# Reordering of ScalarE work in the MoBA attention stretch between the key/value projections and the gate projection

A Trainium2 kernel in Tile, reviewed for correctness before it was run.

## The reference

~~~python
import jax, jax.numpy as jnp
from jax import lax
import numpy as np
D_MODEL = 1024
BATCH = 1
SEQ = 256
DEPTH = 1
MIX_WIDTH = D_MODEL
RET_WIDTH = MIX_WIDTH // 2
MOBA_WIDTH = MIX_WIDTH - RET_WIDTH
HEAD_DIM = 128
RET_HEADS = RET_WIDTH // HEAD_DIM
MOBA_HEADS = MOBA_WIDTH // HEAD_DIM
RET_CHUNK = 128
MOBA_BLOCK = 256
MOBA_TOPK = 3
MOBA_QCHUNK = 32
D_FF = -(-8 * D_MODEL // (3 * 256)) * 256
IN_COLS = 4 * RET_WIDTH + 3 * MOBA_WIDTH
IN_SPLITS = (RET_WIDTH, 2 * RET_WIDTH, 3 * RET_WIDTH, 4 * RET_WIDTH,
             4 * RET_WIDTH + MOBA_WIDTH, 4 * RET_WIDTH + 2 * MOBA_WIDTH)
N_ADA = 6
DEEPNORM_ALPHA = (2 * DEPTH) ** 0.25
DEEPNORM_BETA = (8 * DEPTH) ** -0.25
LN_EPS = 1e-5
kernel_name = "hybrid_retention_moba_adaln_deepnorm"
def layer_norm(x, w=None, b=None):
    xf = x.astype(jnp.float32)
    mu = jnp.mean(xf, axis=-1, keepdims=True)
    var = jnp.mean(jnp.square(xf - mu), axis=-1, keepdims=True)
    y = (xf - mu) * lax.rsqrt(var + LN_EPS)
    if w is not None:
        y = y * w.astype(jnp.float32) + b.astype(jnp.float32)
    return y.astype(x.dtype)
def retention(q, k, v, g):
    B, T, H, d = q.shape
    C = RET_CHUNK
    N = T // C
    lg = jnp.log(1.0 - 2.0 ** (-5.0 - jnp.arange(H, dtype=jnp.float32)))
    pos = jnp.arange(C, dtype=jnp.float32)
    rel = pos[:, None] - pos[None, :]
    intra_decay = jnp.where(rel >= 0, jnp.exp(jnp.maximum(rel, 0.0)[None] * lg[:, None, None]), 0.0)
    q_decay = jnp.exp((pos + 1.0)[None] * lg[:, None])
    k_decay = jnp.exp((C - 1.0 - pos)[None] * lg[:, None])
    chunk_decay = jnp.exp(C * lg)
    def chunks(a):
        return a.reshape(B, N, C, H, d).transpose(0, 3, 1, 2, 4)
    qc, kc, vc = chunks(q), chunks(k * (d ** -0.5)), chunks(v)
    s = jnp.einsum('bhncd,bhnsd->bhncs', qc, kc) * intra_decay[:, None]
    intra = jnp.einsum('bhncs,bhnsd->bhncd', s, vc)
    kv = jnp.einsum('bhnsd,bhnse->nbhde', kc * k_decay[:, None, :, None], vc)
    def step(state, kv_n):
        return chunk_decay[:, None, None] * state + kv_n, state
    _, prev = lax.scan(step, jnp.zeros(kv.shape[1:], kv.dtype), kv)
    inter = jnp.einsum('bhncd,nbhde->bhnce', qc * q_decay[:, None, :, None], prev)
    y = (intra + inter).transpose(0, 2, 3, 1, 4).reshape(B, T, H, d)
    y = layer_norm(y).reshape(B, T, H * d)
    return jax.nn.silu(g) * y
def moba_attention(q, k, v):
    B, T, H, d = q.shape
    L = MOBA_BLOCK
    NB = -(-T // L)
    Tp = NB * L
    QC = MOBA_QCHUNK
    K_SEL = min(MOBA_TOPK, NB - 1)
    scale = d ** -0.5
    slopes = 2.0 ** (-8.0 * (jnp.arange(H, dtype=jnp.float32) + 1.0) / H)
    q = q.transpose(0, 2, 1, 3)
    pad = ((0, 0), (0, 0), (0, Tp - T), (0, 0))
    k = jnp.pad(k.transpose(0, 2, 1, 3), pad)
    v = jnp.pad(v.transpose(0, 2, 1, 3), pad)
    k_blocks = k.reshape(B, H, NB, L, d)
    v_blocks = v.reshape(B, H, NB, L, d)
    k_mean = jnp.mean(k_blocks, axis=3)
    bi = jnp.arange(B)[:, None, None, None]
    hi = jnp.arange(H)[None, :, None, None]
    offs = jnp.arange(L)
    def chunk(i):
        t0 = i * QC
        blk = t0 // L
        t = t0 + jnp.arange(QC)
        q_c = lax.dynamic_slice_in_dim(q, t0, QC, axis=2)
        k_own = lax.dynamic_slice_in_dim(k, blk * L, L, axis=2)
        v_own = lax.dynamic_slice_in_dim(v, blk * L, L, axis=2)
        dist_own = (t[:, None] - (blk * L + offs)[None, :]).astype(jnp.float32)
        s_own = (jnp.einsum('bhqd,bhsd->bhqs', q_c, k_own).astype(jnp.float32) * scale
                 - slopes[:, None, None] * dist_own)
        s_own = jnp.where(dist_own >= 0, s_own, -jnp.inf)
        if K_SEL > 0:
            gate = jnp.einsum('bhqd,bhnd->bhqn', q_c, k_mean).astype(jnp.float32)
            gate = jnp.where(jnp.arange(NB) < blk, gate, -jnp.inf)
            _, idx = lax.top_k(gate, K_SEL)
            k_sel = k_blocks[bi, hi, idx]
            v_sel = v_blocks[bi, hi, idx]
            dist_sel = (t[:, None, None] - (idx[..., None] * L + offs)).astype(jnp.float32)
            s_sel = (jnp.einsum('bhqd,bhqksd->bhqks', q_c, k_sel).astype(jnp.float32) * scale
                     - slopes[:, None, None, None] * dist_sel)
            valid = (jnp.arange(K_SEL) < blk)[:, None]
            s_sel = jnp.where(valid, s_sel, -jnp.inf).reshape(B, H, QC, K_SEL * L)
            p = jax.nn.softmax(jnp.concatenate([s_sel, s_own], axis=-1), axis=-1).astype(v.dtype)
            p_sel = p[..., :K_SEL * L].reshape(B, H, QC, K_SEL, L)
            p_own = p[..., K_SEL * L:]
            out = (jnp.einsum('bhqks,bhqksd->bhqd', p_sel, v_sel)
                   + jnp.einsum('bhqs,bhsd->bhqd', p_own, v_own))
        else:
            p_own = jax.nn.softmax(s_own, axis=-1).astype(v.dtype)
            out = jnp.einsum('bhqs,bhsd->bhqd', p_own, v_own)
        return out
    out = lax.map(chunk, jnp.arange(T // QC))
    return out.transpose(1, 0, 3, 2, 4).reshape(B, T, H * d)
def setup_inputs(seed: int = 0) -> dict:
    key = jax.random.key(seed)
    ks = jax.random.split(key, 12)
    f32 = jnp.float32
    x = jax.random.normal(ks[0], (BATCH, SEQ, D_MODEL), f32)
    c = jax.random.normal(ks[1], (BATCH, D_MODEL), f32)
    w_ada = jax.random.normal(ks[2], (DEPTH, D_MODEL, N_ADA * D_MODEL), f32) * D_MODEL ** -0.5
    b_ada = 0.02 * jax.random.normal(ks[3], (DEPTH, N_ADA * D_MODEL), f32)
    col_scale = jnp.concatenate([
        jnp.ones((2 * RET_WIDTH,), f32), jnp.full((RET_WIDTH,), DEEPNORM_BETA, f32),
        jnp.ones((RET_WIDTH + 2 * MOBA_WIDTH,), f32), jnp.full((MOBA_WIDTH,), DEEPNORM_BETA, f32)])
    w_in = jax.random.normal(ks[4], (DEPTH, D_MODEL, IN_COLS), f32) * D_MODEL ** -0.5 * col_scale
    w_out = jax.random.normal(ks[5], (DEPTH, MIX_WIDTH, D_MODEL), f32) * MIX_WIDTH ** -0.5 * DEEPNORM_BETA
    ln1_w = 1.0 + 0.02 * jax.random.normal(ks[6], (DEPTH, D_MODEL), f32)
    ln1_b = 0.02 * jax.random.normal(ks[7], (DEPTH, D_MODEL), f32)
    w_ffn_in = jax.random.normal(ks[8], (DEPTH, D_MODEL, 2 * D_FF), f32) * D_MODEL ** -0.5
    w_ffn_out = jax.random.normal(ks[9], (DEPTH, D_FF, D_MODEL), f32) * D_FF ** -0.5 * DEEPNORM_BETA
    ln2_w = 1.0 + 0.02 * jax.random.normal(ks[10], (DEPTH, D_MODEL), f32)
    ln2_b = 0.02 * jax.random.normal(ks[11], (DEPTH, D_MODEL), f32)
    return {"x": x, "c": c, "w_ada": w_ada, "b_ada": b_ada, "w_in": w_in, "w_out": w_out,
            "ln1_w": ln1_w, "ln1_b": ln1_b, "w_ffn_in": w_ffn_in, "w_ffn_out": w_ffn_out,
            "ln2_w": ln2_w, "ln2_b": ln2_b}
def reference(x, c, w_ada, b_ada, w_in, w_out, ln1_w, ln1_b, w_ffn_in, w_ffn_out, ln2_w, ln2_b):
    B, T, _ = x.shape
    for l in range(DEPTH):
        mod = jax.nn.silu(c) @ w_ada[l] + b_ada[l]
        sh1, sc1, g1, sh2, sc2, g2 = [m[:, None, :] for m in jnp.split(mod, N_ADA, axis=-1)]
        h = layer_norm(x) * (1.0 + sc1) + sh1
        proj = h @ w_in[l]
        rq, rk, rv, rg, mq, mk, mv = jnp.split(proj, IN_SPLITS, axis=-1)
        y_ret = retention(rq.reshape(B, T, RET_HEADS, HEAD_DIM), rk.reshape(B, T, RET_HEADS, HEAD_DIM),
                          rv.reshape(B, T, RET_HEADS, HEAD_DIM), rg)
        y_moba = moba_attention(mq.reshape(B, T, MOBA_HEADS, HEAD_DIM), mk.reshape(B, T, MOBA_HEADS, HEAD_DIM),
                                mv.reshape(B, T, MOBA_HEADS, HEAD_DIM))
        mix = jnp.concatenate([y_ret, y_moba], axis=-1) @ w_out[l]
        x = layer_norm(DEEPNORM_ALPHA * x + g1 * mix, ln1_w[l], ln1_b[l])
        h = layer_norm(x) * (1.0 + sc2) + sh2
        gate, up = jnp.split(h @ w_ffn_in[l], 2, axis=-1)
        ffn = (jax.nn.silu(gate) * up) @ w_ffn_out[l]
        x = layer_norm(DEEPNORM_ALPHA * x + g2 * ffn, ln2_w[l], ln2_b[l])
    return x
_drawn_inputs = setup_inputs
def setup_inputs(seed=0):
    import zlib
    import numpy as np
    out = dict(_drawn_inputs(seed))
    spreads = {}
    factors = {'b_ada': 2.897, 'ln1_b': 2.787, 'ln2_w': 2.902, 'ln2_b': 2.83}
    for name, (base, spread) in spreads.items():
        noise = np.random.default_rng([zlib.crc32(name.encode()), seed]).standard_normal(out[name].shape)
        drawn = base * np.exp(spread * noise) if base else spread * noise
        out[name] = __import__('jax').numpy.asarray(drawn.astype(out[name].dtype))
    for name, factor in factors.items():
        out[name] = (out[name] * factor).astype(out[name].dtype)
    return out
~~~

## The kernel before

This version passed the check below.

~~~python
from contextlib import ExitStack
import numpy as np
import concourse.bass as bass
import concourse.tile as tile
from concourse import mybir
from concourse.masks import make_identity
from concourse._compat import with_exitstack
F32 = mybir.dt.float32
F32R = mybir.dt.float32r
AF = mybir.ActivationFunctionType
ALU = mybir.AluOpType
AX = mybir.AxisListType
T = 256
D = 1024
HD = 128
NH = 4
P = 128
KT = D // P
D_FF = 2816
NBLK = D_FF // 256
DEFER = NBLK - 4
ALPHA = 2.0 ** 0.25
SCALE = HD ** -0.5
EPS = 1e-5
MASKED = -1.0e30
@with_exitstack
def tile_decoder_layer(ctx: ExitStack, tc: tile.TileContext, x, c, b_ada, ln_rows, ada_u, wa_u, wb_u, wo_u,
                       fi_u, fo_u, decay, dist, out):
    nc = tc.nc
    cst = ctx.enter_context(tc.tile_pool(name="cst", bufs=1))
    wp = ctx.enter_context(tc.tile_pool(name="wp", bufs=4))
    sp = ctx.enter_context(tc.tile_pool(name="sp", bufs=2))
    st = ctx.enter_context(tc.tile_pool(name="st", bufs=4))
    dp = ctx.enter_context(tc.tile_pool(name="dp", bufs=1, space=bass.MemoryType.DRAM))
    pp = ctx.enter_context(tc.tile_pool(name="pp", bufs=2, space=bass.MemoryType.PSUM))
    def bank(name, tag):
        return pp.tile([P, 512], F32, tag=tag, name=name, bufs=4 if tag == "mm" else 2)
    def row4(name, dt=F32):
        return sp.tile([P, D], dt, tag="t4", name=name, bufs=17)
    def cols4(name, n, dt=F32):
        ts = [row4(f"{name}{i}", dt).rearrange("p (k t) -> p k t", k=4) for i in range(n)]
        return ts
    crow = cst.tile([1, D], F32, name="crow")
    nc.scalar.dma_start(crow, c)
    brow = cst.tile([48, P], F32, name="brow")
    nc.scalar.dma_start(brow, b_ada)
    nc.scalar.preload_act_table(AF.Silu)
    ones = cst.tile([1, P], F32, name="ones")
    nc.gpsimd.memset(ones, 1.0)
    ident = cst.tile([P, P], F32, name="ident")
    make_identity(nc, ident)
    mhalf = cst.tile([P, 4], F32, name="mhalf")
    nc.gpsimd.memset(mhalf, -0.5)
    xs = [cst.tile([P, D], F32, name=f"x{t}") for t in range(2)]
    for t in range(2):
        nc.sync.dma_start(xs[t], x[t * P:(t + 1) * P, :])
    bada = cst.tile([P, 24, 2], F32, name="bada")
    def load(src, name, n=1):
        s = wp.tile([P, 2048], F32, tag="ws", bufs=6, name=f"s_{name}")
        for i in range(n):
            cs = slice(i * 2048 // n, (i + 1) * 2048 // n)
            nc.sync.dma_start(s[:, cs], src[:, cs])
        return s
    class Stream:
        def __init__(self, items, depth):
            self.items, self.tiles, self.free = list(items), {}, depth
            self.fill()
        def fill(self):
            while self.items and (callable(self.items[0]) or self.free):
                item = self.items.pop(0)
                if callable(item):
                    item()
                    continue
                name, src, n = item
                self.tiles[name] = load(src, name, n)
                self.free -= 1
        def drop(self):
            self.free += 1
            self.fill()
        def __getitem__(self, name):
            return self.tiles[name]
    def parts_of(name):
        return (wp.tile([P, 2048], F32R, tag="whi", name=f"h_{name}"),
                wp.tile([P, 2048], F32R, tag="wlo", name=f"l_{name}"))
    def split_hi(w, s, pieces=range(2)):
        for i in pieces:
            cs = slice(i * D, (i + 1) * D)
            nc.scalar.copy(w[0][:, cs], s[:, cs])
    def split_lo(w, s, pieces=range(2)):
        for i in pieces:
            cs = slice(i * D, (i + 1) * D)
            nc.vector.tensor_tensor(w[1][:, cs], s[:, cs], w[0][:, cs].bitcast(F32), ALU.subtract)
    def split(s, name):
        w = parts_of(name)
        split_hi(w, s)
        split_lo(w, s)
        return w
    def mm3(o, a, b, first, last, check=True):
        nc.tensor.matmul(o, a[0], b[0], start=first, stop=False, skip_group_check=not check)
        nc.tensor.matmul(o, a[0], b[1], start=False, stop=False, skip_group_check=not check)
        nc.tensor.matmul(o, a[1], b[0], start=False, stop=last, skip_group_check=not check)
    def silu_rows(dst, row):
        for h in range(2):
            cs = slice(h * 512, (h + 1) * 512)
            ps = bank("ps_b", "sm")
            nc.tensor.matmul(ps, ones, row[:, cs], start=True, stop=True)
            nc.scalar.activation(dst[:, cs], ps, AF.Silu)
    def keep_warm(n):
        ps = bank("ps_w", "at")
        nc.tensor.matmul(ps[:, 0:n], ident, xs[0][:, 0:n], start=True, stop=True)
    def gate_row(i, u0):
        ps = bank("ps_r", "sm")
        nc.tensor.transpose(ps[0:8, 0:P], mod[:, u0:u0 + 4, :].rearrange("p u j -> p (u j)"), ident)
        row = st.tile([8, P], F32, tag="row", name=f"row{i}", bufs=2)
        nc.scalar.copy(row, ps[0:8, 0:P])
        nc.scalar.dma_start(gates[i].rearrange("o (k m) -> (o k) m", m=P), row)
    def rstd_of(mv, n, name):
        r = st.tile([P, 4], F32, tag="rstd", name=f"r_{name}")
        v = st.tile([P, 4], F32, tag="veps", name=f"v_{name}")
        nc.vector.tensor_scalar_add(v[:, :n], mv[:, :, 1], EPS)
        nc.gpsimd.tensor_tensor(r[:, :n], v[:, :n], mhalf[:, :n], ALU.pow)
        return r
    def stats(a, name):
        s = st.tile([P, 2, 6], F32, tag="bst", name=f"s_{name}")
        for h in range(2):
            nc.vector.bn_stats(s[:, h, :], a[:, h * 512:(h + 1) * 512])
        mv = st.tile([P, 1, 2], F32, tag="mv", name=f"mv_{name}")
        nc.vector.bn_aggr(mv[:, 0, :], s)
        return mv, rstd_of(mv, 1, name)
    cb = row4("cb")
    mod = cst.tile([P, 24, 2], F32, name="mod")
    gates = [dp.tile([1, D], F32, name=f"gate{i}") for i in range(2)]
    order = lambda: tc.manual_schedule(engines={mybir.EngineType.DVE, mybir.EngineType.Activation, mybir.EngineType.PE,
                                               mybir.EngineType.SP})
    def ada_dot(acc, s, j):
        junk = sp.tile([P, D], F32, tag="junk", name="junk", bufs=1)
        nc.vector.scalar_tensor_tensor(junk, s[:, j * D:(j + 1) * D], 1.0, cb, ALU.mult, ALU.mult,
                                       accum_out=acc[:, j:j + 1])
    def ada_bias(u, acc):
        (nc.vector if u < 8 else nc.gpsimd).tensor_tensor(mod[:, u, :], acc, bada[:, u, :], ALU.add)
    accs = {}
    def dot(u, js=(0, 1)):
        for j in js:
            if j == 0:
                accs[u] = st.tile([P, 2], F32, tag="acc", name=f"acc{u}")
            ada_dot(accs[u], stream[f"ada{u}"], j)
        if j:
            stream.drop()
            ada_bias(u, accs[u])
    def ada(u):
        s = load(ada_u[u], f"ada{u}")
        acc = st.tile([P, 2], F32, tag="acc", name=f"acc{u}")
        for j in range(2):
            ada_dot(acc, s, j)
        ada_bias(u, acc)
    xhT = cols4("xhT", 2)
    xh = [row4(f"xh{t}") for t in range(2)]
    hx = cols4("h", 2)
    hh = cols4("h_hi", 2, F32R)
    hl = cols4("h_lo", 2, F32R)
    dec = [row4(f"dec{i}")[:, 0:768].rearrange("p (h n) -> p h n", h=2) for i in range(2)]
    dst = cst.tile([P, 384], F32, name="dst")
    lnw = [row4("ln1w"), row4("ln1b")]
    g1b = row4("g1b")
    def rows_bcast(ts, i0):
        for i, t in enumerate(ts):
            nc.sync.dma_start(t, ln_rows[i0 + i:i0 + i + 1, :].to_broadcast([P, D]))
    def ada_item(u, n=1):
        return f"ada{u}", ada_u[u], n
    def wb_item(i):
        return f"wb{i}", wb_u[i], 1
    def wo_item(i):
        return f"wo{i}", wo_u[(i + 2) % 4], 1
    items = []
    for kt in range(KT):
        items += [ada_item(kt, 2), (f"wa{kt}", wa_u[kt], 2)]
    items += [ada_item(8), wb_item(0)]
    items += [lambda i=i: nc.sync.dma_start(dec[i], decay[:, 2 * i:2 * i + 2, :]) for i in range(2)]
    items += [ada_item(9), wb_item(1), ada_item(10), wb_item(2), ada_item(11), lambda: nc.sync.dma_start(dst, dist)]
    for i in range(3, 6):
        items += [wb_item(i), ada_item(9 + i)]
    for i in range(4):
        items += [wo_item(i)] + ([ada_item(15 + i)] if i < 3 else [])
    items.append(lambda: nc.sync.dma_start(g1b, gates[0].to_broadcast([P, D])))
    items.append(lambda: rows_bcast(lnw, 0))
    fi = [(f"fi{i // 2}{i % 2}", fi_u[i], 1 + i // 3) for i in range(4)]
    items += [ada_item(18), fi[0], ada_item(19), fi[1], fi[2], fi[3]]
    def x_normalize(t, q):
        cs = slice(q * 512, (q + 1) * 512)
        nc.scalar.activation(xh[t][:, cs], xs[t][:, cs], AF.Identity, bias=xm[t], scale=xr[t][:, 0:1])
    def x_transpose(t, q):
        ps = bank("ps_t", "mm")
        for k in range(4):
            kt = q * 4 + k
            nc.tensor.transpose(ps[:, k * P:(k + 1) * P], xh[t][:, kt * P:(kt + 1) * P], ident)
        return ps
    def x_copy(t, q, ps):
        nc.scalar.copy(xhT[q][:, :, t * P:(t + 1) * P], ps.rearrange("p (k n) -> p k n", n=P))
    def modulate(kt):
        nc.scalar.activation(hx[kt // 4][:, kt % 4, :], xhT[kt // 4][:, kt % 4, :], AF.Identity,
                             bias=mod[:, kt, 0:1], scale=mod[:, kt, 1:2])
    def h_hi(kt):
        nc.scalar.activation(hh[kt // 4][:, kt % 4, :], xhT[kt // 4][:, kt % 4, :], AF.Identity,
                             bias=mod[:, kt, 0:1], scale=mod[:, kt, 1:2])
    def h_lo(kt):
        xk, hk, lk = (z[kt // 4][:, kt % 4, :] for z in (hx, hh, hl))
        nc.vector.tensor_tensor(lk, xk, hk.bitcast(F32), ALU.subtract)
    def proj_plain(sw, ms):
        xk = hx[0][:, 0, :]
        for m in ms:
            o = pa[m // 2][:, (m % 2) * T:(m % 2) * T + T]
            nc.tensor.matmul(o, sw[:, m * P:(m + 1) * P], xk, start=m % 2 == 0, stop=False, skip_group_check=True)
    def proj(kt, w, groups=(range(8), range(8, 12)), rows=True):
        hk, lk = (z[kt // 4][:, kt % 4, :] for z in (hh, hl))
        for ms in groups:
            for i, b in ((0, hk), (1, hk), (0, lk)):
                for m in ms:
                    nc.tensor.matmul(pa[m // 2][:, (m % 2) * T:(m % 2) * T + T], w[i][:, m * P:(m + 1) * P], b,
                                     start=kt == 0 and i == 0 and b is hk and m % 2 == 0,
                                     stop=kt == KT - 1 and b is lk, skip_group_check=True)
        for t in range(2 * rows):
            ts = slice(t * P, (t + 1) * P)
            mm3(pa[6 + t], (hk[:, ts], lk[:, ts]), (w[0][:, 1536:2048], w[1][:, 1536:2048]), kt == 0, kt == KT - 1)
    rqT, rkT, mqT, mkT = (row4(n).rearrange("p (h t) -> p h t", t=T) for n in ("rqT", "rkT", "mqT", "mkT"))
    rv, mv_, sg = (row4(n).rearrange("p (t n) -> p t n", t=2) for n in ("rv", "mv", "sg"))
    y = [row4(f"y{t}") for t in range(2)]
    yh = [row4(f"yh{q}", F32R).rearrange("p (k t) -> p k t", t=T) for q in range(2)]
    yl = [row4(f"yl{q}", F32R).rearrange("p (k t) -> p k t", t=T) for q in range(2)]
    def heads(ps):
        return ps.rearrange("p (h t) -> p h t", t=T)
    class Retention:
        def __init__(self, h):
            self.h, self.cs = h, slice(h * P, (h + 1) * P)
        def scores(self):
            h = self.h
            self.ps = bank("ps_s", "at")
            nc.tensor.matmul(self.ps[:, 0:256], rkT[:, h, 0:P], rqT[:, h, :], start=True, stop=True)
            nc.tensor.matmul(self.ps[:, 256:384], rkT[:, h, P:T], rqT[:, h, P:T], start=True, stop=True)
        def decays(self):
            self.a = row4("a")[:, 0:384]
            nc.vector.tensor_tensor(self.a, self.ps[:, 0:384], dec[self.h // 2][:, self.h % 2, :], ALU.mult)
        def values(self):
            a, cs = self.a, self.cs
            self.po = bank("ps_o", "sm")
            nc.tensor.matmul(self.po[:, 0:P], a[:, 0:P], rv[:, 0, cs], start=True, stop=True)
            nc.tensor.matmul(self.po[:, P:T], a[:, P:T], rv[:, 0, cs], start=True, stop=False)
            nc.tensor.matmul(self.po[:, P:T], a[:, T:384], rv[:, 1, cs], start=False, stop=True)
        def stats(self):
            self.mv = st.tile([P, 2, 2], F32, tag="mvr", name="mvr")
            ss = [st.tile([P, 6], F32, tag="bsr", name="bsr") for _ in range(2)]
            for t in range(2):
                nc.vector.bn_stats(ss[t], self.po[:, t * P:(t + 1) * P])
            for t in range(2):
                nc.vector.bn_aggr(self.mv[:, t, :], ss[t])
            nm, self.m = (st.tile([P, 2], F32, tag=f"rm{i}", name=f"rm{i}{self.h}") for i in range(2))
            nc.vector.tensor_scalar_mul(nm, self.mv[:, :, 0], -1.0)
            self.r = rstd_of(self.mv, 2, f"ret{self.h}")
            nc.gpsimd.tensor_tensor(self.m, nm, self.r[:, 0:2], ALU.mult)
        def norm(self):
            for t in range(2):
                nc.scalar.activation(y[t][:, self.cs], self.po[:, t * P:(t + 1) * P], AF.Identity, bias=self.m[:, t:t + 1],
                                     scale=self.r[:, t:t + 1])
    class Moba:
        def __init__(self, h):
            self.h, self.cs = h, slice(h * P, (h + 1) * P)
        def scores(self):
            h = self.h
            self.ps = bank("ps_ms", "at")
            nc.tensor.matmul(self.ps[:, 0:P], mqT[:, h, 0:P], mkT[:, h, 0:P], start=True, stop=True)
            nc.tensor.matmul(self.ps[:, P:384], mqT[:, h, P:T], mkT[:, h, :], start=True, stop=True)
        def bias(self):
            ar = row4("ma")
            self.a, self.aT = ar[:, 0:384], ar[:, 512:896]
            self.nm = st.tile([P, 2], F32, tag="nm", name="nm")
            nc.vector.scalar_tensor_tensor(self.a, dst, 2.0 ** (-2.0 * (self.h + 1)), self.ps[:, 0:384],
                                           ALU.mult, ALU.add)
            for t, rs in enumerate((slice(0, P), slice(P, 384))):
                nc.vector.tensor_reduce(self.nm[:, t:t + 1], self.a[:, rs], AX.X, ALU.max, negate=True)
        def exp(self):
            self.sm = st.tile([P, 2], F32, tag="smx", name="smx")
            for t, rs in enumerate((slice(0, P), slice(P, 384))):
                nc.scalar.activation(self.a[:, rs], self.a[:, rs], AF.Exp, bias=self.nm[:, t:t + 1],
                                     accum_out=self.sm[:, t:t + 1])
        def transpose(self):
            self.pt = bank("ps_pt", "sm")
            for i in range(3):
                nc.tensor.transpose(self.pt[:, i * P:(i + 1) * P], self.a[:, i * P:(i + 1) * P], ident)
        def copy(self):
            nc.scalar.copy(self.aT, self.pt[:, 0:384])
        def recip(self):
            self.rc = st.tile([P, 2], F32, tag="rc", name="rc")
            nc.vector.reciprocal(self.rc, self.sm)
        def scale(self):
            for t, rs in enumerate((slice(0, P), slice(P, 384))):
                nc.scalar.mul(self.a[:, rs], self.a[:, rs], self.rc[:, t:t + 1])
        def values(self, po):
            aT, cs = self.aT, self.cs
            c0 = self.h % 2 * T
            nc.tensor.matmul(po[:, c0:c0 + T], mv_[:, 0, cs], aT[:, 0:T], start=True, stop=False,
                             skip_group_check=True)
            nc.tensor.matmul(po[:, c0 + P:c0 + T], mv_[:, 1, cs], aT[:, T:384], start=False, stop=True,
                             skip_group_check=True)
    def y_transpose(t):
        ps = bank("ps_y", "sm")
        for k in range(4):
            nc.tensor.transpose(ps[:, k * P:(k + 1) * P], y[t][:, k * P:(k + 1) * P], ident)
        return ps.rearrange("p (k n) -> p k n", n=P)
    def y_hi(dst, ps):
        nc.scalar.copy(dst, ps)
    def y_lo(dst, ps, hi):
        nc.vector.tensor_tensor(dst, ps, hi.bitcast(F32), ALU.subtract)
    def proj_keys(half, w, k):
        kt = half * 4 + k
        for m in range(4):
            cs = slice(k * 512 + m * P, k * 512 + (m + 1) * P)
            mm3(pmk[m // 2][:, (m % 2) * T:(m % 2) * T + T], (w[0][:, cs], w[1][:, cs]),
                (hh[half][:, k, :], hl[half][:, k, :]), kt == 0 and m % 2 == 0, kt == KT - 1, check=False)
    def proj_rows(half, w, k, tiles):
        kt = half * 4 + k
        for t in range(2):
            a = (hh[half][:, k, t * P:(t + 1) * P], hl[half][:, k, t * P:(t + 1) * P])
            mm3(tiles[t], a, (w[0][:, k * 512:(k + 1) * 512], w[1][:, k * 512:(k + 1) * 512]),
                kt == 0, kt == KT - 1)
    def unit(name):
        w = parts_of(name)
        return w, stream[name]
    def lo_done(w, s):
        split_lo(w, s)
        stream.drop()
    def out_rows(po, t, steps):
        for h, i in steps:
            kt = (i + 4) % KT
            a = tuple(z[kt // 4][:, kt % 4, t * P:(t + 1) * P] for z in (yh, yl))
            w = wo[(kt // 2 + 2) % 4]
            cs = slice((kt % 2) * D + h * 512, (kt % 2) * D + (h + 1) * 512)
            mm3(po[h], a, (w[0][:, cs], w[1][:, cs]), i == 0, i == KT - 1)
    class Norm:
        def __init__(self, t, ps, g, w, b, name):
            self.t, self.ps, self.g, self.w, self.b, self.n = t, ps, g, w, b, f"{name}{t}"
            self.s = st.tile([P, 3, 6], F32, tag="bsn", name=f"bs_{self.n}")
            self.pieces = 0
            self.mv = st.tile([P, 1, 2], F32, tag="mv", name=f"mv_{self.n}")
            self.tmp = row4(f"tmp_{self.n}")
        def add(self, c0, ps, scale=ALPHA):
            cs = slice(c0, c0 + ps.shape[-1])
            r = xs[self.t][:, cs]
            nc.vector.tensor_tensor(self.tmp[:, cs], ps, self.g[:, cs], ALU.mult)
            nc.vector.scalar_tensor_tensor(r, r, scale, self.tmp[:, cs], ALU.mult, ALU.add)
            return r
        def residual(self, c0, ps, gated=False):
            if gated:
                r = xs[self.t][:, c0:c0 + ps.shape[-1]]
                nc.vector.tensor_tensor(r, r, ps, ALU.add)
            else:
                r = self.add(c0, ps)
            nc.vector.bn_stats(self.s[:, self.pieces, :], r)
            self.pieces += 1
        def center(self):
            nc.vector.bn_aggr(self.mv[:, 0, :], self.s[:, :self.pieces, :])
            self.r = rstd_of(self.mv, 1, self.n)
            for h in range(2):
                cs = slice(h * 512, (h + 1) * 512)
                nc.vector.scalar_tensor_tensor(self.tmp[:, cs], xs[self.t][:, cs], self.mv[:, 0, 0:1], self.w[:, cs],
                                               ALU.subtract, ALU.mult)
        def affine(self, cs):
            nc.vector.scalar_tensor_tensor(xs[self.t][:, cs], self.tmp[:, cs], self.r[:, 0:1], self.b[:, cs],
                                           ALU.mult, ALU.add)
    h2h = [row4(f"h2h{t}", F32R).rearrange("p (k n) -> p k n", n=P) for t in range(2)]
    h2l = [row4(f"h2l{t}", F32R).rearrange("p (k n) -> p k n", n=P) for t in range(2)]
    def row_rstd(x, scratch, total, s5, meanwhile=None):
        nm, sq, v, r, m = (s5[:, i:i + 1] for i in range(5))
        nc.vector.tensor_scalar(total, total, -1.0 / D, 0.0, ALU.mult, ALU.add, accum_out=nm)
        nc.scalar.activation(scratch, x, AF.Square, bias=nm, accum_out=sq)
        if meanwhile:
            meanwhile()
        nc.vector.tensor_scalar(v, sq, 1.0 / D, EPS, ALU.mult, ALU.add)
        nc.gpsimd.tensor_tensor(r, v, mhalf[:, 0:1], ALU.pow)
    class MixNorm:
        def __init__(self, t, ps):
            self.t, self.ps = t, ps
            self.sums, self.total = (st.tile([P, 2], F32, tag=f"mn{i}", name=f"mn{i}{t}") for i in range(2))
            self.s5 = st.tile([P, 5], F32, tag="s5", name=f"s5{t}")
            self.tmp = row4(f"tmp1{t}")
        def residual(self, h):
            cs = slice(h * 512, (h + 1) * 512)
            r = xs[self.t][:, cs]
            nc.vector.tensor_tensor(self.tmp[:, cs], self.ps[h], g1b[:, cs], ALU.mult)
            nc.vector.scalar_tensor_tensor(r, r, ALPHA, self.tmp[:, cs], ALU.mult, ALU.add,
                                           accum_out=self.sums[:, h:h + 1])
        def variance(self, scratch, meanwhile=None):
            row_rstd(xs[self.t], scratch, self.sums, self.s5, meanwhile)
        def center(self, h):
            cs = slice(h * 512, (h + 1) * 512)
            nc.vector.scalar_tensor_tensor(self.tmp[:, cs], xs[self.t][:, cs], self.s5[:, 0:1], lnw[0][:, cs],
                                           ALU.add, ALU.mult)
        def affine(self, h):
            cs = slice(h * 512, (h + 1) * 512)
            nc.vector.scalar_tensor_tensor(xs[self.t][:, cs], self.tmp[:, cs], self.s5[:, 3:4], lnw[1][:, cs],
                                           ALU.mult, ALU.add, accum_out=self.total[:, h:h + 1])
    class FfnInput:
        def __init__(self, t, total):
            self.t, self.total = t, total
            self.xh, self.ps = row4(f"xh2{t}"), []
            self.f = row4(f"hf{t}").rearrange("p (k n) -> p k n", n=P)
            self.st = st.tile([P, 5], F32, tag="st5", name=f"st5{t}")
        def variance(self, meanwhile=None):
            row_rstd(xs[self.t], self.xh, self.total, self.st, meanwhile)
        def normalize(self):
            for q in range(2):
                cs = slice(q * 512, (q + 1) * 512)
                nc.vector.tensor_scalar(self.xh[:, cs], xs[self.t][:, cs], self.st[:, 0:1], self.st[:, 3:4],
                                        ALU.add, ALU.mult)
        def transpose(self, qs=range(2)):
            for q in qs:
                ps = bank("ps_t2", "sm")
                for k in range(4):
                    kt = 4 * q + k
                    nc.tensor.transpose(ps[:, k * P:(k + 1) * P], self.xh[:, kt * P:(kt + 1) * P], ident)
                self.ps.append(ps)
        def modulate(self, ks):
            for k in ks:
                nc.scalar.activation(self.f[:, k, :], self.ps[k // 4][:, (k % 4) * P:(k % 4 + 1) * P], AF.Identity,
                                     bias=mod[:, 12 + k, 0:1], scale=mod[:, 12 + k, 1:2])
        def part_hi(self, k0, n):
            ks = slice(k0, k0 + n)
            nc.scalar.copy(h2h[self.t][:, ks, :], self.f[:, ks, :])
        def part_lo(self, k0, n):
            ks = slice(k0, k0 + n)
            nc.vector.tensor_tensor(h2l[self.t][:, ks, :], self.f[:, ks, :], h2h[self.t][:, ks, :].bitcast(F32),
                                    ALU.subtract)
    def ffn_half(ps, t, i, u):
        for k in range(4):
            kt = 4 * i + k
            cs = slice(k * 512, (k + 1) * 512)
            mm3(ps, (h2h[t][:, kt, :], h2l[t][:, kt, :]), (u[0][:, cs], u[1][:, cs]), kt == 0, kt == KT - 1)
    def plain(ps, f, u, ks):
        for kt in ks:
            nc.tensor.matmul(ps, f[:, kt, :], u[kt // 4][:, (kt % 4) * 512:(kt % 4 + 1) * 512],
                             start=kt == 0, stop=kt == KT - 1)
    def split_steps(ps, t, u, ks):
        for kt in ks:
            cs = slice(kt % 4 * 512, (kt % 4 + 1) * 512)
            mm3(ps, (h2h[t][:, kt, :], h2l[t][:, kt, :]), (u[0][:, cs], u[1][:, cs]), kt == 0, kt == KT - 1)
    def swiglu(ps):
        s = st.tile([P, 256], F32, tag="sl", name="sl", bufs=2)
        nc.scalar.activation(s, ps[:, 0:256], AF.Silu)
        nc.vector.tensor_tensor(s, s, ps[:, 256:512], ALU.mult)
        return s
    def hidden(s, t, gt):
        pt = bank("ps_gt", "sm")
        for k in range(2):
            nc.tensor.transpose(pt[:, k * P:(k + 1) * P], s[:, k * P:(k + 1) * P], ident)
        pvw = pt[:, 0:256].rearrange("p (k n) -> p k n", n=P)
        dh = gt[:, 0:2, t * P:(t + 1) * P]
        nc.scalar.copy(dh, pvw)
        nc.vector.tensor_tensor(gt[:, 2:4, t * P:(t + 1) * P], pvw, dh.bitcast(F32), ALU.subtract)
    def ffn_out(b, gt, w, t, h, dst=None, c0=0, first=False, last=False):
        for k in range(2):
            a = (gt[:, k, t * P:(t + 1) * P], gt[:, 2 + k, t * P:(t + 1) * P])
            o = acc[t][h] if dst is None else dst
            cs = slice(k * D + h * 512 + c0, k * D + h * 512 + c0 + o.shape[-1])
            mm3(o, a, (w[0][:, cs], w[1][:, cs]), (b == 0 or first) and k == 0, (b == NBLK - 1 or last) and k == 1)
    def new_gt(b):
        return row4(f"gt{b}", F32R).rearrange("p (k t) -> p k t", k=4)
    with order():
        stream = Stream(items, 6)
        silu_rows(cb, crow)
        xm, xr = [], []
        for t in range(2):
            mv, r = stats(xs[t], f"ln0_{t}")
            xr.append(r)
            xm.append((mv, st.tile([P, 1], F32, tag="m1", name=f"m{t}")))
        def x_shift(t):
            mv, m = xm[t]
            nc.vector.scalar_tensor_tensor(m, mv[:, 0, 0:1], -1.0, xr[t][:, 0:1], ALU.mult, ALU.mult)
            xm[t] = m
        pbt = bank("ps_bt", "sm")
        nc.tensor.transpose(pbt[:, 0:48], brow, ident[0:48, 0:48])
        nc.scalar.copy(bada.rearrange("p u j -> p (u j)"), pbt[:, 0:48])
        nc.gpsimd.tensor_scalar_add(bada[:, 0:8, 1:2], bada[:, 0:8, 1:2], 1.0)
        nc.gpsimd.tensor_scalar_add(bada[:, 12:20, 1:2], bada[:, 12:20, 1:2], 1.0)
        keep_warm(512)
        x_shift(0)
        x_normalize(0, 0)
        x_normalize(0, 1)
        dot(0, (0,))
        x_shift(1)
        x_normalize(1, 0)
        dot(0, (1,))
        p00 = x_transpose(0, 0)
        p10 = x_transpose(1, 0)
        p01 = x_transpose(0, 1)
        nc.vector.tensor_scalar(hx[0][:, 0, 0:P], p00[:, 0:P], mod[:, 0, 1:2], mod[:, 0, 0:1], ALU.mult, ALU.add)
        nc.scalar.activation(hx[0][:, 0, P:T], p10[:, 0:P], AF.Identity, bias=mod[:, 0, 0:1], scale=mod[:, 0, 1:2])
        sw, w = stream["wa0"], parts_of("wa0")
        nc.scalar.copy(hh[0][:, 0, :], hx[0][:, 0, :])
        firsts = [slice(512, 1024), slice(1024, 1536), slice(1536, 2048)]
        for cs in firsts:
            nc.scalar.copy(w[0][:, cs], sw[:, cs])
        x_normalize(1, 1)
        x_copy(0, 0, p00)
        x_copy(1, 0, p10)
        h_lo(0)
        for cs in firsts:
            nc.vector.tensor_tensor(w[1][:, cs], sw[:, cs], w[0][:, cs].bitcast(F32), ALU.subtract)
        pa = [bank(f"pa{i}", "at" if i < 2 else "sm") for i in range(4)]
        proj_plain(sw, range(4))
        proj(0, w, (range(4, 8),), False)
        p11 = x_transpose(1, 1)
        x_copy(0, 1, p01)
        x_copy(1, 1, p11)
        pa += [bank(f"pa{i}", "mm") for i in range(4, 8)]
        proj(0, w, (range(8, 12),))
        stream.drop()
        for kt in range(1, KT):
            dot(kt)
            sw, w = stream[f"wa{kt}"], parts_of(f"wa{kt}")
            split_hi(w, sw, range(1 + (kt > 1)))
            h_hi(kt)
            modulate(kt)
            split_hi(w, sw, range(1 + (kt > 1), 2))
            split_lo(w, sw, (0,))
            if kt == 1:
                h_lo(kt)
            split_lo(w, sw, (1,))
            if kt > 1:
                h_lo(kt)
            stream.drop()
            proj(kt, w)
        rets, mobas = [Retention(h) for h in range(NH)], [Moba(h) for h in range(NH)]
        w, sw = unit("wb0")
        dot(8)
        split_hi(w, sw)
        lo_done(w, sw)
        dot(9, (0,))
        nc.scalar.copy(rqT[:, 0:2, :], heads(pa[0]))
        nc.scalar.copy(rkT[:, 0:2, :], heads(pa[2]))
        nc.scalar.copy(rqT[:, 2:4, :], heads(pa[1]))
        nc.vector.tensor_copy(rkT[:, 2:4, :], heads(pa[3]))
        for i in range(2):
            nc.scalar.mul(mqT[:, 2 * i:2 * i + 2, :], heads(pa[4 + i]), SCALE)
        for i in range(2):
            nc.scalar.copy(rv[:, i, :], pa[6 + i])
        for h in range(2):
            rets[h].scores()
            rets[h].decays()
        dot(9, (1,))
        pmk = [bank(f"pmk{i}", "mm") for i in range(2)]
        w1, sw1 = unit("wb1")
        split_hi(w1, sw1)
        proj_keys(0, w, 0)
        rets[0].values()
        rets[2].scores()
        split_lo(w1, sw1, (0,))
        rets[2].decays()
        proj_keys(0, w, 1)
        rets[0].stats()
        rets[1].values()
        rets[3].scores()
        rets[0].norm()
        rets[3].decays()
        proj_keys(0, w, 2)
        rets[1].stats()
        split_lo(w1, sw1, (1,))
        stream.drop()
        dot(10, (0,))
        rets[1].norm()
        proj_keys(0, w, 3)
        rets[2].values()
        rets[2].stats()
        dot(10, (1,))
        proj_keys(1, w1, 0)
        proj_keys(1, w1, 1)
        rets[3].values()
        w2, sw2 = unit("wb2")
        split_hi(w2, sw2)
        rets[2].norm()
        split_lo(w2, sw2, (0,))
        rets[3].stats()
        split_lo(w2, sw2, (1,))
        stream.drop()
        rets[3].norm()
        for k in range(2, 4):
            proj_keys(1, w1, k)
        dot(11)
        w3, sw3 = unit("wb3")
        for i in range(2):
            nc.scalar.copy(mkT[:, 2 * i:2 * i + 2, :], heads(pmk[i]))
        split_hi(w3, sw3)
        pmv = [bank(f"pmv{t}", "mm") for t in range(2)]
        proj_rows(0, w2, 0, pmv)
        split_lo(w3, sw3, (0,))
        proj_rows(0, w2, 1, pmv)
        mobas[0].scores()
        mobas[1].scores()
        mobas[0].bias()
        mobas[0].exp()
        proj_rows(0, w2, 2, pmv)
        mobas[1].bias()
        mobas[1].exp()
        mobas[2].scores()
        mobas[0].recip()
        mobas[0].scale()
        split_lo(w3, sw3, (1,))
        stream.drop()
        w4, sw4 = unit("wb4")
        split_hi(w4, sw4, (0,))
        proj_rows(0, w2, 3, pmv)
        mobas[2].bias()
        mobas[2].exp()
        mobas[3].scores()
        mobas[1].recip()
        mobas[1].scale()
        mobas[3].bias()
        mobas[3].exp()
        mobas[2].recip()
        dot(12, (0,))
        mobas[3].recip()
        proj_rows(1, w3, 0, pmv)
        mobas[0].transpose()
        mobas[0].copy()
        proj_rows(1, w3, 1, pmv)
        mobas[1].transpose()
        mobas[2].scale()
        mobas[3].scale()
        mobas[1].copy()
        proj_rows(1, w3, 2, pmv)
        mobas[2].transpose()
        split_hi(w4, sw4, (1,))
        dot(12, (1,))
        mobas[2].copy()
        proj_rows(1, w3, 3, pmv)
        mobas[3].transpose()
        mobas[3].copy()
        lo_done(w4, sw4)
        dot(13)
        prg = [bank(f"prg{t}", "mm") for t in range(2)]
        for t in range(2):
            nc.scalar.copy(mv_[:, t, :], pmv[t])
        dot(14)
        w5, sw5 = unit("wb5")
        split_hi(w5, sw5)
        lo_done(w5, sw5)
        pmo = [bank(f"pmo{k}", "at") for k in range(2)]
        for k in range(2):
            proj_rows(0, w4, k, prg)
            if k == 1:
                gate_row(0, 8)
            for m in mobas[2 * k:2 * k + 2]:
                m.values(pmo[k])
        for k in range(2, 4):
            proj_rows(0, w4, k, prg)
        wo = [None] * 4
        wo[0], so0 = unit("wo0")
        split_hi(wo[0], so0)
        dot(15)
        lo_done(wo[0], so0)
        nc.scalar.preload_act_table(AF.Silu)
        for k in range(2):
            hs = slice(2 * k, 2 * k + 2)
            y_hi(yh[1][:, hs, :], heads(pmo[k]))
            y_lo(yl[1][:, hs, :], heads(pmo[k]), yh[1][:, hs, :])
        for k in range(4):
            proj_rows(1, w5, k, prg)
        wo[1], so1 = unit("wo1")
        split_hi(wo[1], so1)
        lo_done(wo[1], so1)
        dot(16, (0,))
        for t in range(2):
            nc.scalar.activation(sg[:, t, :], prg[t], AF.Silu)
            nc.vector.tensor_tensor(y[t][:, 0:512], y[t][:, 0:512], sg[:, t, :], ALU.mult)
        dot(16, (1,))
        wo[2], so2 = unit("wo2")
        split_hi(wo[2], so2)
        pw0 = [bank(f"pw0{h}", "mm") for h in range(2)]
        out_rows(pw0, 0, [(h, i) for i in range(2) for h in range(2)])
        out_rows(pw0, 0, [(0, 2)])
        for t in range(2):
            ts = slice(t * P, (t + 1) * P)
            pv = y_transpose(t)
            y_hi(yh[0][:, :, ts], pv)
            y_lo(yl[0][:, :, ts], pv, yh[0][:, :, ts])
            if t == 0:
                out_rows(pw0, 0, [(1, 2)])
        lo_done(wo[2], so2)
        out_rows(pw0, 0, [(h, 3) for h in range(2)])
        wo[3], so3 = unit("wo3")
        split_hi(wo[3], so3)
        lo_done(wo[3], so3)
        dot(17, (0,))
        out_rows(pw0, 0, [(h, i) for i in range(4, 6) for h in range(2)] + [(h, i) for h in range(2) for i in (6, 7)])
        pw1 = [bank(f"pw1{h}", "mm") for h in range(2)]
        rows1 = [(h, i) for h in range(2) for i in range(KT)]
        n0, n1 = MixNorm(0, pw0), MixNorm(1, pw1)
        f0, f1 = FfnInput(0, n0.total), FfnInput(1, n1.total)
        gts = [new_gt(b) for b in range(2)]
        n0.residual(0)
        n0.residual(1)
        n0.variance(f0.xh, lambda: dot(17, (1,)))
        n0.center(0)
        n0.center(1)
        n0.affine(0)
        n0.affine(1)
        f0.variance(lambda: dot(18, (0,)))
        dot(18, (1,))
        out_rows(pw1, 1, rows1[:15])
        f0.normalize()
        n1.residual(0)
        dot(19, (0,))
        f0.transpose()
        out_rows(pw1, 1, rows1[15:])
        f0.modulate(range(6))
        w00, raw00 = unit("fi00")
        split_hi(w00, raw00, (0,))
        n1.residual(1)
        n1.variance(f1.xh, lambda: dot(19, (1,)))
        n1.center(0)
        n1.center(1)
        w01, raw01 = unit("fi01")
        raw = [raw00, raw01]
        src1 = [stream["fi10"], stream["fi11"]]
        w11 = parts_of("fi11")
        split_hi(w11, src1[1], (0,))
        f0.modulate(range(6, KT))
        f0.part_hi(4, 4)
        n1.affine(0)
        n1.affine(1)
        def early_lo():
            split_lo(w11, src1[1], (0,))
        f1.variance(early_lo)
        f0.part_lo(4, 4)
        split_hi(w11, src1[1], (1,))
        split_hi(w00, raw00, (1,))
        split_hi(w01, raw01, (0,))
        ps00, ps10 = (bank(f"gu{i}0", "at") for i in range(2))
        plain(ps00, f0.f, raw, range(KT - 2))
        f1.normalize()
        split_lo(w11, src1[1], (1,))
        split_lo(w00, raw00)
        plain(ps10, f0.f, src1, range(4))
        plain(ps00, f0.f, raw, range(KT - 2, KT))
        f1.transpose((0,))
        split_steps(ps10, 0, w11, range(4, 6))
        f1.transpose((1,))
        split_steps(ps10, 0, w11, range(6, KT))
        f1.modulate(range(4))
        f1.part_hi(0, 4)
        f1.part_lo(0, 4)
        f1.modulate(range(4, KT))
        f1.part_hi(4, 4)
        split_hi(w01, raw01, (1,))
        split_lo(w01, raw01, (0,))
        f1.part_lo(4, 4)
        split_lo(w01, raw01, (1,))
        s00 = swiglu(ps00)
        s10 = swiglu(ps10)
        f0.part_hi(0, 4)
        w10 = split(src1[0], "fi10")
        f0.part_lo(0, 4)
    ps01 = bank("gu01", "mm")
    ffn_half(ps01, 1, 0, w00)
    ffn_half(ps01, 1, 1, w01)
    hidden(s00, 0, gts[0])
    hidden(s10, 0, gts[1])
    hidden(swiglu(ps01), 1, gts[0])
    ps11 = bank("gu11", "mm")
    ffn_half(ps11, 1, 0, w10)
    ffn_half(ps11, 1, 1, w11)
    hidden(swiglu(ps11), 1, gts[1])
    acc = [[bank(f"acc{t}{h}", "mm") for h in range(2)] for t in range(2)]
    wo0 = split(load(fo_u[0], "fo0"), "fo0")
    wo1 = split(load(fo_u[1], "fo1"), "fo1")
    for t in range(2):
        for h in range(2):
            ffn_out(0, gts[0], wo0, t, h)
    pending = [(1, gts[1], wo1)]
    g2b = row4("g2b")
    ln2 = [row4("ln2w"), row4("ln2b")]
    rows_bcast(ln2, 2)
    whole = [(t, h) for t in range(2) for h in range(2)]
    for b in range(2, NBLK):
        gt = new_gt(b)
        ps = [bank(f"gu{b}{t}", "at") for t in range(2)]
        for i in range(2):
            w = split(load(fi_u[2 * b + i], f"fi{b}{i}"), f"fi{b}{i}")
            for t in range(2):
                ffn_half(ps[t], t, i, w)
        for t in range(2):
            hidden(swiglu(ps[t]), t, gt)
        if b <= DEFER:
            for t, h in whole:
                for i, (n, g, w) in enumerate(pending):
                    ffn_out(n, g, w, t, h, last=n == DEFER - 1 and h == 1)
            pending = []
        pending.append((b, gt, split(load(fo_u[b], f"fo{b}"), f"fo{b}") if b < DEFER else None))
        if 3 <= b < 7:
            ada(17 + b)
        if b == 7:
            gate_row(1, 20)
        if b == 8:
            nc.sync.dma_start(g2b, gates[1].to_broadcast([P, D]))
    def gated(b):
        s = load(fo_u[b], f"fo{b}")
        for k in range(2):
            cs = slice(k * D + 512, (k + 1) * D)
            nc.vector.tensor_tensor(s[:, cs], s[:, cs], g2b[:, 512:D], ALU.mult)
        return split(s, f"fo{b}")
    pending = [(b, gt, gated(b)) for b, gt, _ in pending]
    norms = [Norm(t, acc[t], g2b, ln2[0], ln2[1], "n2") for t in range(2)]
    pieces = [slice(0, 512), slice(512, 768), slice(768, D)]
    tail = [bank(f"tail{i}", "at")[:, 0:256] for i in range(2)]
    tail0 = bank("tail00", "sm")
    n0, n1 = norms
    with order():
        for n, g, w in pending:
            ffn_out(n, g, w, 0, 0)
        for n, g, w in pending:
            ffn_out(n, g, w, 0, 1, tail0, 0, n == DEFER)
        for n, g, w in pending:
            ffn_out(n, g, w, 1, 0)
        for i in range(2):
            for n, g, w in pending:
                ffn_out(n, g, w, 1, 1, tail[i], 256 * i, n == DEFER)
        for t in range(2):
            norms[t].add(512, acc[t][1])
        n0.residual(0, acc[0][0])
        n0.residual(512, tail0, True)
        n0.center()
        for cs in pieces:
            n0.affine(cs)
        n1.residual(0, acc[1][0])
        for i in range(2):
            n1.residual(512 + 256 * i, tail[i], True)
        n1.center()
        for cs in pieces:
            n1.affine(cs)
    for t in range(2):
        for cs in pieces:
            nc.sync.dma_start(out[t * P:(t + 1) * P, cs], xs[t][:, cs])
def _constants():
    s = np.arange(P, dtype=np.float64)[:, None]
    t = np.arange(T, dtype=np.float64)[None, :]
    d = t - s
    h = np.arange(NH, dtype=np.float64)
    gam = (1.0 - 2.0 ** (-5.0 - h))[:, None, None]
    full = np.where(d >= 0, gam ** np.maximum(d, 0.0), 0.0) * SCALE
    decay = np.concatenate([full, full[:, :, :P]], axis=2).transpose(1, 0, 2)
    tt = np.arange(P, dtype=np.float64)[:, None]
    sc = np.arange(T, dtype=np.float64)[None, :]
    d0 = tt - sc[:, :P]
    d1 = tt + P - sc
    dd = np.concatenate([d0, d1], axis=1)
    dist = np.where(dd >= 0, -dd, MASKED)
    return np.ascontiguousarray(decay, dtype=np.float32), np.ascontiguousarray(dist, dtype=np.float32)
def _layout(x, c, w_ada, b_ada, w_in, w_out, ln1_w, ln1_b, w_ffn_in, w_ffn_out, ln2_w, ln2_b):
    def units(w):
        n = w.shape[1]
        per = 2048 // n
        return w.reshape(-1, per, P, n).transpose(0, 2, 1, 3).reshape(-1, P, 2048)
    wt = w_ada[0].reshape(D, 6, KT, P).transpose(1, 2, 3, 0)
    bt = b_ada[0].reshape(6, KT, P)
    def pairs(a):
        def both(i, j):
            return np.stack([a[i], a[j]], axis=2)
        def one(i):
            return a[i].reshape((4, 2, P) + a.shape[3:]).swapaxes(1, 2)
        return np.concatenate([both(0, 1), one(2), both(3, 4), one(5)], axis=0)
    ada_u = pairs(wt).reshape(24, P, 2048)
    bada = pairs(bt).transpose(0, 2, 1).reshape(48, P)
    w = w_in[0]
    rq, rk, rv, rg, mq, mk, mv = (w[:, i * 512:(i + 1) * 512] for i in range(7))
    wa_u = np.concatenate([rq, rk, mq, rv], axis=1).reshape(KT, P, 2048)
    wb_u = np.concatenate([units(mk), units(mv), units(rg)], axis=0)
    wo_u = units(w_out[0])
    gate = w_ffn_in[0][:, :D_FF].reshape(D, NBLK, 256)
    up = w_ffn_in[0][:, D_FF:].reshape(D, NBLK, 256)
    gu = np.concatenate([gate, up], axis=2).transpose(1, 0, 2).reshape(NBLK * D, 512)
    fi_u = units(gu)
    fo_u = units(w_ffn_out[0])
    ln_rows = np.stack([ln1_w[0], ln1_b[0], ln2_w[0], ln2_b[0]])
    return [x[0], c, bada, ln_rows, ada_u, wa_u, wb_u, wo_u, fi_u, fo_u]
_INS = ['x', 'c', 'w_ada', 'b_ada', 'w_in', 'w_out', 'ln1_w', 'ln1_b', 'w_ffn_in', 'w_ffn_out', 'ln2_w', 'ln2_b']
_NAMES = ['x', 'c', 'b_ada', 'ln_rows', 'w_ada', 'w_in_a', 'w_in_b', 'w_out', 'w_ffn_in', 'w_ffn_out', 'decay', 'dist']
_OUTS = [((T, D), 'float32')]
def kernel(**inputs):
    import concourse.bacc as _bacc
    from concourse.bass_utils import run_bass_kernel_spmd as _run
    nc = _bacc.Bacc("TRN2", target_bir_lowering=False, num_devices=1)
    host = _layout(**{n: np.asarray(inputs[n]) for n in _INS}) + list(_constants())
    arrays, args = {}, []
    for name, a in zip(_NAMES, host):
        a = np.ascontiguousarray(a)
        arrays[f"in_{name}_dram"] = a
        args.append(nc.dram_tensor(f"in_{name}_dram", a.shape, mybir.dt.from_np(a.dtype), kind="ExternalInput").ap())
    for i, (shape, dtype) in enumerate(_OUTS):
        dt = mybir.dt.from_np(np.dtype(dtype))
        args.append(nc.dram_tensor(f"out_{i}_dram", shape, dt, kind="ExternalOutput").ap())
    with tile.TileContext(nc) as tc:
        tile_decoder_layer(tc, *args)
    r = _run(nc, [arrays], core_ids=[0])
    return r.results[0]["out_0_dram"].reshape(1, T, D)
~~~

## The change

The change shortens the ScalarE critical path through the MoBA softmax. The second half of the `wb4` high split now runs where ScalarE would wait for the last head's bias, and head 2 is scaled as soon as its reciprocal is ready. Head 3's transposed-score copy moves behind the evacuation of `pmv`, so the value rows and their PSUM banks are released sooner. The arithmetic is unchanged; only the issue order differs.

~~~diff
--- before.py
+++ after.py
@@ -610,34 +610,34 @@
         mobas[2].exp()
         mobas[3].scores()
         mobas[1].recip()
         mobas[1].scale()
+        split_hi(w4, sw4, (1,))
         mobas[3].bias()
         mobas[3].exp()
         mobas[2].recip()
+        mobas[2].scale()
         dot(12, (0,))
         mobas[3].recip()
         proj_rows(1, w3, 0, pmv)
         mobas[0].transpose()
         mobas[0].copy()
         proj_rows(1, w3, 1, pmv)
         mobas[1].transpose()
-        mobas[2].scale()
         mobas[3].scale()
         mobas[1].copy()
         proj_rows(1, w3, 2, pmv)
         mobas[2].transpose()
-        split_hi(w4, sw4, (1,))
         dot(12, (1,))
         mobas[2].copy()
         proj_rows(1, w3, 3, pmv)
         mobas[3].transpose()
-        mobas[3].copy()
         lo_done(w4, sw4)
         dot(13)
         prg = [bank(f"prg{t}", "mm") for t in range(2)]
         for t in range(2):
             nc.scalar.copy(mv_[:, t, :], pmv[t])
+        mobas[3].copy()
         dot(14)
         w5, sw5 = unit("wb5")
         split_hi(w5, sw5)
         lo_done(w5, sw5)
~~~

## The check

The check is the build for the chip, then a run in the instruction-level simulator with its race detector on. The run must end, and the outputs must be finite and agree with the reference within bounds. The ways it can end:

A. it passes
B. a data race: two accesses to the same memory (SBUF, PSUM or DRAM) that nothing orders, a PSUM bank conflict among them
C. a semaphore race: a wait that different increments can meet, or an increment or clear that is not ordered with a wait and can change what the wait sees
D. deadlock or hang: instructions wait on each other for ever, whether the build finds the cycle, the simulator stops, or the run times out
E. NaN or inf turns up in an output or on the way
F. wrong values: finite, but they differ from the reference by more than the check allows
G. a read of memory that was never written or still holds another tile's data, or an access out of bounds
H. the build refuses the kernel: no space, an operand or instruction that the hardware rules do not allow, or a check of the builder such as low-precision accumulation
I. the chip stops the program with an error

## The review, before the run

The edited block is inside `with order():`, so DVE, Activation, PE and SP issue in program order. All three moved calls are ScalarE calls. The questions are whether a consumer now precedes its producer in the text, and whether an in-order wait now closes a cycle.

**`split_hi(w4, sw4, (1,))`, moved up.** It reads columns 1024–2047 of `sw4` and writes the same columns of `w4[0]`.
- `wb_item` has `n=1`, so one DMA fills the whole `ws` tile. The earlier `split_hi(w4, sw4, (0,))` already waits for that DMA, so no new load is awaited.
- The `whi` slot is also already held. With 4 buffers, `w4` takes `wb0`'s slot, whose last reader is `proj_keys(0, w, 3)`, far earlier on PE.
- Its reader `lo_done(w4, sw4)` still follows, and so does the `stream.drop()` inside it. The order of drops (`dot(12, (1,))`, then `lo_done(w4)`, then `dot(13)`) is unchanged, so the SP load sequence is the same.

**`mobas[2].scale()`, moved up.** It needs `rc` from `mobas[2].recip()`, which is the line directly above it.
- DVE order is bias 2, recip 1, bias 3, recip 2, first half of dot 12, recip 3. ScalarE order is exp 2, scale 1, split, exp 3, scale 2.
- Recip 2 needs only exp 2. Bias 3 needs `mobas[3].scores()` on PE, which needs an `at` bank freed by `mobas[1].bias()`. None of these waits on scale 2, so there is no cycle.
- The reader `mobas[2].transpose()` still comes later.
- `mobas[3].scale()` stays after recip 3 and before `mobas[3].transpose()`.

**`mobas[3].copy()`, moved down past the `pmv` copies.** This place deserves the least trust, because a PSUM bank is held longer and a new tile is first written ahead of the copy.
- The `pmv` copies need `proj_rows(1, w3, 3, pmv)`, which PE issues before `mobas[3].transpose()`. ScalarE therefore waits on nothing that needs the copy.
- `sm` has 2 banks, and the order is pt0, pt1, pt2, pt3, then `ps_r` in `gate_row(0, 8)`. `ps_r` reuses pt2's bank, freed by `mobas[2].copy()`. pt3's bank is next wanted by `y_transpose(0)`, long after the copy.
- `prg` uses `mm`: pa4–7, pmk0–1, pmv0–1, prg0–1 over 4 banks. `prg` therefore reuses the `pmk` banks, emptied by the `mkT` copies.
- `mv_` is now first written before the copy. The copy writes `aT` in a `ma` tile already first written by `bias()`, so the `t4` first-write order does not change. At that point cb, 2 `hh`, 2 `hl`, 2 `y` and 4 `ma` are live; with `mv_` that is 12 of 17 slots. No slot `mv_` could need depends on the copy alone, since the `ma` tiles are freed only by `values()`, which reads `mv_` itself.
- The reader `mobas[3].values(pmo[1])` comes later, after both `aT` and `mv_` are written in program order.

**PSUM conflicts.** The PSUM page of the Trainium skill makes two engines in one bank and quadrant an error. While ScalarE reads pt3, PE next writes `prg` and `pmo` in `mm` and `at` banks, then `ps_r` in the other `sm` bank. The dependency tracking serialises any same-bank pair of two engines within a tile.

**Small tiles.** `nm`, `smx` and `rc` have 4 buffers for 4 heads, with unchanged first-write order. `acc` and the GpSimd `ada_bias` adds are untouched.

**Activation tables.** Exp 2 and exp 3 still precede `preload_act_table(AF.Silu)`. The moved copies and multiplications involve no other transcendental.

**Numerics.** Every instruction has the same operands and every read sees the same version of its data. Results should match the earlier version. No shape, dtype, index or access pattern changes, and no new uninitialised read appears.

**Semaphores.** None is written by hand. Waits are regenerated from the dependencies, and every producer still precedes its consumer in the trace.

A 0.95, B 0.01, C 0.005, D 0.02, E 0.002, F 0.005, G 0.003, H 0.004, I 0.001

Forecast: A

## The result

The version passed the check.

## An earlier try

An earlier version of this change read memory that it had not written, or went out of bounds:

~~~text
RuntimeError: Attempt to read data for sbuf tensor ma_1065 (id: 194) accessed memory that's potentially conflicting with
  - rkT_112 (line 39, id: 33)
~~~

From that version to this one:

~~~diff
--- before.py
+++ after.py
@@ -636,6 +636,7 @@
         prg = [bank(f"prg{t}", "mm") for t in range(2)]
         for t in range(2):
             nc.scalar.copy(mv_[:, t, :], pmv[t])
+        mobas[3].copy()
         dot(14)
         w5, sw5 = unit("wb5")
         split_hi(w5, sw5)
~~~

## Which parts matter

Each of these was run through the same check:

- the change without its part at lines 614 to 614 (from `mobas[3].bias()`) of the kernel before: read memory that it had not written, or went out of bounds ("RuntimeError: Attempt to read data for sbuf tensor h_wb4_1040 (id: 188) accessed memory that's potentially conflicting with /   - h_wb0_714 (line 83, id: 121)")
- the change without its part at lines 617 to 617 (from `dot(12, (0,))`) of the kernel before: gave wrong values ("output 0 (1, 256, 1024): relative error 2.427e-01 (under 2e-2 is asked for); farthest at (0, 155, 940): 16.77994728088379 for 1.8994988203048706")
- the change without its part at lines 624 to 624 (from `mobas[2].scale()`) of the kernel before: gave wrong values ("output 0 (1, 256, 1024): relative error 3.313e-02 (under 2e-2 is asked for); farthest at (0, 132, 940): 1.414669156074524 for 2.660562515258789")

## Why

The change moves three ScalarE pieces of work and alters no operand. It holds because each piece still runs exactly once, after its inputs and before its readers in the text, and because no moved call makes ScalarE wait for something that needs a later ScalarE call.

**Second half of the `wb4` high split.** `split_hi(w4, sw4, (1,))` is the only writer of columns 1024 to 2047 of `w4[0]`, and `lo_done(w4, sw4)` reads them through `split_lo`. The source tile was loaded by one DMA, already awaited by the first half. The run without the insertion at line 614 shows what losing the call does. The refused read names `h_wb4_1040` and `h_wb0_714`, so in the slot `w4` takes, the unwritten half still holds the `wb0` weights. This confirms the slot count: tag `whi` has 4 buffers, and the fifth B unit reuses the first one's.

**Scaling of head 2.** `scale` works in place: `nc.scalar.mul(self.a[:, rs], self.a[:, rs], self.rc[:, t:t + 1])`. It must run once, after `mobas[2].recip()` and before `mobas[2].transpose()`. Its new place is directly below `recip`. Two runs bound this from both sides:
- Without the insertion at line 617, head 2 is never normalised, and the relative error is 2.427e-01.
- Without the deletion at line 624, head 2 is divided twice by its sum before the transpose, and the error is 3.313e-02.

In both runs memory is fully written and ordered, so only the comparison with the reference catches the slip.

**Copy of head 3.** `mobas[3].copy()` is the only writer of columns 512 to 895 of head 3's `ma` tile; `bias()` writes columns 0 to 383 of it. `mobas[3].values(pmo[1])` reads those later columns. The earlier try had the deletion but not the new call. The read was then refused against `rkT_112`, which shares tag `t4` with `ma`. Head 3 is the only head left without a copy there, so `ma_1065` must be its tile. The added line below the `pmv` copies, still ahead of `values`, cured it.

**Waits.** The `pmv` copies now stand ahead of `mobas[3].copy()` on ScalarE. They need `proj_rows(1, w3, 3, pmv)`, which PE issues before `mobas[3].transpose()`, so nothing they wait for depends on the copy. The next `sm` tile, `ps_r` in `gate_row(0, 8)`, takes the bank freed by `mobas[2].copy()`. The `prg` tiles take the `pmk` banks, emptied by the `mkT` copies. Head 3's longer hold on its `sm` bank therefore blocks neither. `mv_` now receives its first write before the copy, and by count 12 of the 17 `t4` slots are then in use, so it need not wait for an `ma` tile.

**Not settled.** No run above tries a place for any of the three calls other than its old and its new one, so how far they could move is open. Leaving the old split or the old head 3 copy in place beside the new one should only repeat the same write; no such run is shown. No time was printed, so any gain in speed is not shown.

## On a chip

The PSUM page of the Trainium skill says that two engines in one bank and quadrant at once raise an error on the chip. Safety there rests on the generated waits keeping ScalarE's later read of head 3's transposed scores apart from PE's writes to the same bank. No chip run and no timing is shown, so correctness on silicon and the intended saving both stay open.

## The review in hindsight

The forecast was right. The deciding step was pairing each moved call with its producer and its reader: "It needs `rc` from `mobas[2].recip()`, which is the line directly above it", and "The reader `mobas[3].values(pmo[1])` comes later". The earlier try and the runs without the insertions at lines 614 and 617 each break one such pair; the run without the deletion at line 624 keeps the order and doubles the in-place `scale`.

The slot claim "`w4` takes `wb0`'s slot" is confirmed by the tool message that names `h_wb4_1040` against `h_wb0_714`.

One check was left implicit. The review never said outright that each removed call reappears exactly once. That count is what the earlier try and all three partial runs turn on, and for the in-place `scale` a second call fails the check just as none does.

## What to carry to other kernels

When a change only moves calls, match every deleted line with one inserted line first, then place each between its producer and its reader. In the simulator, a lost write into a reused slot showed up here as a refused read of an older tile's bytes. The lost and the doubled in-place update read only written memory and showed up only as wrong values, so count in-place calls with most care.
